# A change to a kernel

A Trainium2 kernel in raw Bass. Each change is traced through the code before it is run; then its result is given, and at the end why.

## The inputs

From the reference program:

~~~python
D_MODEL = 1024
BATCH = 1
SEQ = 512
DEPTH = 2
CTX_LEN = 256
GRID_W = 64
N_MOD = 6
RMS_EPS = 1e-6
NEG_INF = -1e30
D_POOL = D_MODEL // 2
POOL_WINDOWS = (2, 4, 8, 16)
D_POOL_GROUP = D_POOL // len(POOL_WINDOWS)
NA_HEAD_DIM = 64
D_NA = D_MODEL - D_POOL
NA_HEADS = D_NA // NA_HEAD_DIM
WIN_R = 8
WIN_C = 16
D_IN_EVEN = D_POOL + 3 * D_NA
RW_HEAD = 64
RW_HEADS = D_MODEL // RW_HEAD
DECAY_LORA = 64
AAA_LORA = 64
GATE_LORA = 128
GN_EPS = 64e-5
D_FF = 4 * D_MODEL
MEM_LEN = 256
HEAD_DIM = 64
N_CONV_GROUPS = 6
CONV_CH = N_CONV_GROUPS * HEAD_DIM
CONV_WIDTH = 31
N_Q_HEADS = 6
N_KV_HEADS = 2
SWA_Q = N_Q_HEADS * HEAD_DIM
SWA_KV = N_KV_HEADS * HEAD_DIM
WINDOW = 128
BLOCK = 128
N_MEM_HEADS = 4
MEM_W = N_MEM_HEADS * HEAD_DIM
D_MIX = CONV_CH + SWA_Q + MEM_W
D_IN = 2 * CONV_CH + SWA_Q + 2 * SWA_KV + MEM_W
D_FF_2 = 2816
ROPE_THETA = 10000.0
EPS = 1e-6
_drawn_inputs = setup_inputs
def setup_inputs(seed=0):
    out = dict(first_inputs(seed))
    for name, value in second_inputs(seed + 1).items():
        if name != "x":
            out[name + "_2"] = value
    return out
def setup_inputs(seed=0):
    import zlib
    import numpy as np
    out = dict(_drawn_inputs(seed))
    spreads = {}
    factors = {'ev_rpb': 8.0,
     'rw_w1': 8.0,
     'rw_w2': 8.0,
     'rw_a0': 3.79,
     'rw_a1': 4.809,
     'rw_a2': 4.802,
     'rw_kk': 3.08,
     'rw_lnb': 8.0,
     'ffn1_norm_2': 4.893,
     'mix_norm_2': 4.823,
     'conv_b_2': 2.883,
     'conv_ln_g_2': 4.988,
     'conv_ln_b_2': 5.543,
     'swa_q_norm_2': 8.0,
     'swa_k_norm_2': 8.0,
     'swa_sinks_2': 50.472,
     'mem_norm_2': 8.0,
     'mem_q_norm_2': 8.0,
     'mem_k_norm_2': 8.0,
     'ffn2_norm_2': 5.398}
    for name, (base, spread) in spreads.items():
        noise = np.random.default_rng([zlib.crc32(name.encode()), seed]).standard_normal(out[name].shape)
        drawn = base * np.exp(spread * noise) if base else spread * noise
        out[name] = jnp.asarray(drawn.astype(out[name].dtype))
    for name, factor in factors.items():
        out[name] = (out[name] * factor).astype(out[name].dtype)
    return out
~~~

## The kernel

This version passes the check below. Parts that the changes do not touch are left out, as marked.

~~~python
from collections import defaultdict
from contextlib import ExitStack
import numpy as np
import concourse.bass as bass
from concourse import mybir
P = 128
D = 1024
KD = D // P
LAT = 512
CTX = 256
TOK = LAT + CTX
FF1 = 4096
# ... lines 13 to 15 left out
C = 64
# ... lines 17 to 25 left out
LEVELS = 6
# ... lines 27 to 56 left out
def pack_panels(a):
    panels = []
    def add(w):
        rows, cols = w.shape
        full = np.zeros((KD * P, COLS), np.float32)
        full[:rows, :cols] = w
# ... lines 63 to 91 left out
    second = np.concatenate([a["rw_w2"][0].reshape(P, D), a["rw_a2"][0].reshape(P, D), a["rw_g2"][0]], 1)
    panels.append(np.concatenate([second, np.zeros((P, PANEL - 3 * D), np.float32)], 1).reshape(P, KD, COLS))
# ... lines 94 to 163 left out
CONST_PARTS = (("ident", P), ("head_ones", P), ("rotate", P), ("gram_mask", 2 * 2 * C),
               ("level", (LEVELS - 1) * C), ("level_t", (LEVELS - 1) * C), ("ident2", C), ("pool_edge", 2 * 15), ("inv_freq", 1),
# ... lines 166 to 171 left out
def pack_constants():
# ... lines 173 to 179 left out
    same = p[:, None] // C == p[None, :] // C
    half = C // 2
    first = p[None, :] % C < half
    put("rotate", np.where(same & first & (p[:, None] == p[None, :] + half), -1.0, 0.0)
        + np.where(same & ~first & (p[:, None] == p[None, :] - half), 1.0, 0.0))
# ... lines 185 to 187 left out
    for j in range(LEVELS - 1):
        m = 1 << j
        levels.append((s // m % 2 == 1) & (t // m == s // m - 1))
    levels_t = [(t // (1 << j) % 2 == 1) & (s // (1 << j) == t // (1 << j) - 1) for j in range(LEVELS - 1)]
    put("level", np.concatenate(levels, 1))
# ... lines 193 to 199 left out
    put("inv_freq", (10000.0 ** (-(2 * (p % half)).astype(np.float32) / C)).astype(np.float32)[:, None])
# ... lines 201 to 215 left out
def build_program(nc, panels, vecs, consts, x_in, c_in, mem_in, pool_w, bias, pos, window_in, out, x_save):
    npanels = panels.shape[0]
    with ExitStack() as ctx:
# ... lines 219 to 221 left out
        def sem(name):
            if name not in sems:
                sems[name] = ctx.enter_context(nc.semaphore(name))
            return sems[name]
# ... lines 226 to 237 left out
        ps = ctx.enter_context(nc.psum_tensor("ps", [P, 8, 512], F32))
# ... lines 239 to 301 left out
        def left_block(w, rows, cols):
            return w[:, QUARTER[rows], SIDE[cols]]
# ... lines 304 to 406 left out
        ITEMS = 8
# ... lines 408 to 444 left out
        GROUPS, SIZE = 3, 4
        state = sb("state", [P, 2, 2, C])
        omka = sb("omka", [P, KD])
        w_sb = sb("w", [P, 2, C])
        token_stat = w_sb[:, 1, 0:TOK // P]
        chunk_decay = sb("chunk_decay", [P, 2, CHUNKS, 2])
        RUN = CTX
        reset_mask, v_turned = reset[:, 0:RUN], reset[:, RUN:RUN + LAT]
        state_sum = sb("state_sum", [P, 2, C])
        soft = state_sum[:, 0, 0:16]
        BLOCK = CHUNKS * C
        LAT_CHUNKS = LAT // C
        KR = 2 * LAT + CTX
        bk = [area(Y0 + d * 2 * BLOCK, CHUNKS // 2, 4, C) for d in range(2)]
        kr_at = [[Y0 + 4 * BLOCK + (2 * par + d) * KR for d in range(2)] for par in range(2)]
        kr_lat = [[area(o, LAT_CHUNKS, 2, C) for o in pair] for pair in kr_at]
        kr_ctx = [[area(o + 2 * LAT, CTX_CHUNKS, C) for o in pair] for pair in kr_at]
        F0 = Y0 + 4 * BLOCK + 4 * KR
        f_kk = area(F0, CHUNKS, C)
        f_b = [area(F0 + (1 + d) * TOK, CHUNKS, C) for d in range(2)]
        f_k = [area(F0 + (3 + d) * TOK, CHUNKS, C) for d in range(2)]
        f_inv = [area(RING0 + d * TOK, CHUNKS, C) for d in range(2)]
        f_inc = area(RING0 + 2 * TOK, CHUNKS, C)
        SETS0 = RING0 + 3 * TOK
        SET = 2 * SIZE * (2 * P + 2 * C)
        bkn, uv, xt, bv = [], [], [], []
        for par in range(2):
            o = SETS0 + par * SET
            bkn.append([area(o + d * SIZE * P, SIZE, P) for d in range(2)])
            uv.append([area(o + (2 + d) * SIZE * P, SIZE // 2, 2, P) for d in range(2)])
            xt.append([area(o + 4 * SIZE * P + d * SIZE * C, SIZE // 2, 2, C) for d in range(2)])
            bv.append(area(o + 4 * SIZE * P + 2 * SIZE * C, 2, 2, SIZE // 2, C))
        CG0 = SETS0 + 2 * SET
        couple = [area(CG0 + d * 6 * SIZE * C, 3, 2, SIZE, C) for d in range(2)]
        X1 = CG0 + 12 * SIZE * C
        x_sb = [area(o, SIZE // 2, 2, C) for o in (F0 + 5 * TOK, X1)]
        lx_sb = [area(X1 + (1 + d) * SIZE * C, 2, SIZE // 2, C) for d in range(2)]
        assert F0 + 5 * TOK + SIZE * C == Y0 + 2 * UNIT and X1 + 3 * SIZE * C == RING0 + 3 * PANEL
        chunked = lambda f: f.rearrange("p (c t) -> p c t", t=C)
        E_HALF = float(np.exp(-0.5))
        def half(h):
            return slice(C * h, C * h + C)
        def first_chunk(d, g):
            return ((LAT_CHUNKS, 0, SIZE), (LAT_CHUNKS, SIZE, 0))[d][g]
        def places(d, g):
            for q in range(SIZE // 2):
                for e in range(2):
                    yield q, e, 1 - e, first_chunk(d, g) + 2 * q + e
        def place(d, g, s):
            l = s if d == 0 else SIZE - 1 - s
            return l // 2, l % 2, 1 - l % 2, first_chunk(d, g) + l
        def kk_part(par, d, c, h):
            return kr_lat[par][d][half(h), c, 0, :] if c < LAT_CHUNKS else kr_ctx[par][d][half(h), c - LAT_CHUNKS, :]
        def blocks(d):
            first, second = slice(C // 2 * d, C // 2 * d + C // 2), slice(C // 2 * (1 - d), C // 2 * (1 - d) + C // 2)
            return first, second
        def shifted(at, part):
            return slice(at + part.start, at + part.stop)
# ... lines 503 to 508 stand in the diff
            return x.rearrange("p a b -> p (a b)")
        def flat2(x):
            return x.rearrange("p a b c -> p (a b) c")
        def to_states(group):
            p, g = divmod(group, GROUPS)
            return (CHUNKS - 1) * p + SIZE * (g + 1) - (g == GROUPS - 1)
        def ys(group):
            p, g = divmod(group, GROUPS)
            return LAT_CHUNKS * p + SIZE * g
        LEVEL_STEPS = LEVELS - 1
        PREP_STEPS = 1 + 3 * LEVEL_STEPS
        SCAN_AT = (1, 2, 3, 5, 6, 7, 9, 10, 11, 13, 14, 15)
        RECIPS = 6
        FEATURES = (
            {1: [("square", 0, 0)], 3: [("norm", 0, 0)], 4: [("root", 0, 0)], 5: [("recip", 0, 0), ("lora", 0, 0)],
             6: [("recip", 0, 1), ("lora", 0, 1)], 7: [("recip", 0, 2), ("lora", 1, 0)], 8: [("recip", 0, 3), ("lora", 1, 1)],
             9: [("recip", 0, 4), ("rate_k", 0, 0)], 10: [("recip", 0, 5), ("rate_k", 1, 0)], 11: [("kk", 0, 0), ("run", 0, 0)],
             12: [("run", 0, 1), ("run", 0, 2)], 13: [("run", 1, 0), ("exp", 0, 0)], 14: [("run", 1, 1)], 15: [("run", 1, 2)]},
            {1: [("key", 0, 0)], 2: [("rate", 0, 0)], 3: [("kr", 0, 0)], 4: [("kr", 0, 1)], 5: [("kr", 0, 2)],
             6: [("exp", 1, 0)]},
            {1: [("key", 1, 0)], 2: [("rate", 1, 0)], 3: [("kr", 1, 0)], 4: [("kr", 1, 1)], 5: [("kr", 1, 2)],
             6: [("k_sum", 0, 0)], 7: [("bonus", 0, 0)], 9: [("bk", 0, 0)], 10: [("bk", 0, 1)], 12: [("bk", 1, 0)],
             13: [("bk", 1, 1)]})
        READOUT = {1: "centre", 4: "turn", 5: "bonus", 6: "var", 7: "root", 8: "recip0", 9: "recip1", 10: "recip2",
                   11: "recip3", 12: "scale", 13: "shift", 14: "gate"}
        def rwkv_steps(e):
            for slot in FEATURES:
                for k in sorted(slot):
                    for what, d, i in slot[k]:
                        e["feature"](0, what, d, i)
            groups = GROUPS * PAIRS
            for t in range(groups + 1):
                for k in range(PREP_STEPS):
                    if t < groups:
                        e["prep"](t, 0, k)
                    if t > 0 and k in SCAN_AT:
                        s, part = divmod(SCAN_AT.index(k), 3)
                        e["scan"](t - 1, s, part)
                    if t < groups:
                        e["prep"](t, 1, k)
                    for what, d, i in FEATURES[t % GROUPS].get(k, ()):
                        if t // GROUPS + 1 < PAIRS:
                            e["feature"](t // GROUPS + 1, what, d, i)
                    if t % GROUPS == 1 and t > GROUPS and k in READOUT:
                        e["readout"](t // GROUPS - 1, READOUT[k])
            for k in sorted(READOUT):
                e["readout"](PAIRS - 1, READOUT[k])
        def lora_count(p, d, i):
            return 8 * p + 4 * d + 2 * i
        def misc_banks():
            plan, last = {}, [None, None]
            def use(key, signal, value):
                b = len(plan) % 2
                plan[key] = (4 + b, last[b])
                last[b] = (signal, value)
            def prep(t, d, k):
                if k == 0:
                    use(("small", t, d), f"x_ready{d}", LEVEL_STEPS * t + 1)
                elif k == 2:
                    use(("turned", t, d), f"bkn_ready{d}", t + 1)
# ... lines 569 to 632 left out
            def more(name, k=1):
                n[name] += k
                return n[name]
            def one(name):
                n[name] += 1
                return 1
# ... lines 639 to 718 left out
        def _(pool):
# ... lines 720 to 757 left out
            def tables():
                pool.wait_ge(sem("x_chunk"), 4 * KD)
                pool.dma_start(pos_i.bitcast(I32), pos).then_inc(sem("pos"), 16)
                pool.dma_start(window, window_in).then_inc(sem("pos"), 16)
# ... lines 762 to 769 left out
        def _(pe):
# ... lines 771 to 793 left out
            def rows(w, lo, width, src, tok, cols, ready=None):
# ... lines 795 to 806 left out
                ins.then_inc(sem("row"), one("row"))
# ... lines 808 to 858 left out
            def even_in():
# ... lines 860 to 865 left out
                rows(panel(), 0, 512, H, range(TOK // P), 0)
# ... lines 867 to 873 left out
            def attention(pairs, l):
# ... lines 875 to 892 left out
                for i in range(len(pairs) + 2):
                    if i < len(pairs):
                        pair = pairs[i]
                        for part in ("biased", "raw"):
                            if pair[part] is not None:
# ... lines 898 to 900 left out
                                for h in range(2):
                                    ins = pe.matmul(ps[:, bank + h, 0:pair[part].shape[1]], pair["q"][half(h)],
                                                    pair[part][half(h)], start=True, stop=True)
# ... lines 904 to 913 left out
                    if i >= 2:
# ... lines 915 to 920 left out
                        for t in range(w // P):
                            for h in range(2):
                                ins = pe.matmul(ps[half(h), 7, 0:P], pairs[j]["values"][h][t], turned_tile(j, h, w, t),
# ... lines 924 to 997 left out
            def seven(w, src, total):
                q = more("seven") - 1
                product(1, w, src, total)
                first = n["tile"]
                product(2, w, src, total)
                pe.wait_ge(sem("tile_free"), first)
# ... lines 1004 to 1039 left out
            def odd_in():
# ... lines 1041 to 1061 left out
                for _ in range(2):
                    rows(panel(), 0, COLS, MIX, range(TOK // P), 0, ready=ready)
# ... lines 1064 to 1071 left out
                pe.wait_ge(sem("lora"), more("lora", 3))
                if n["norm"] > 0:
                    pe.wait_ge(sem("var"), n["norm"])
            def misc(*key):
                bank, free = MISC[key]
                if free:
                    pe.wait_ge(sem(free[0]), free[1])
                return bank
            def prep(t, d, k):
                p, g = divmod(t, GROUPS)
                par, lat = t % 2, g > 0
                if k == 0:
                    if g == 0:
                        pe.wait_ge(sem(f"keys{d}"), p + 1)
                        pe.wait_ge(sem("decayed"), 2 * p + d + 1)
                    bank = misc("small", t, d)
                    for q, e, pos, c in places(d, g):
                        o = (2 * q + pos) * C
                        for h in range(2):
                            ins = pe.matmul(ps[half(h), bank, o:o + C], bk[d][half(h), c // 2, 2 * e + pos, :],
                                            kk_part(p % 2, d, c, h), start=True, stop=True)
                    ins.then_inc(sem(f"small{d}"), one(f"small{d}"))
                    if t > 0:
                        pe.wait_ge(sem(f"z_ready{d}"), (LEVELS * t))
                    for q, e, pos, c in places(d, g):
                        o = (2 * q + pos) * 2 * C
                        for h in range(2):
                            right = flat(kr_lat[p % 2][d][half(h), c, :, :]) if lat else kk_part(p % 2, d, c, h)
                            ins = pe.matmul(ps[:, 2 * d + h, o:o + (2 * C if lat else C)],
                                            flat(bk[d][half(h), c // 2, 2 * e:2 * e + 2, :]), right, start=True, stop=True)
                    ins.then_inc(sem(f"big{d}"), one(f"big{d}"))
                elif k == 1:
                    pe.wait_ge(sem(f"z_ready{d}"), LEVELS * t + 1)
                    bank, _ = MISC[("small", t, d)]
                    turn_inverse(t, d, ps[:, bank, 2 * P:4 * P])
                    pe.wait_ge(sem(f"couple{d}"), t + 1)
                    pe.wait_ge(sem(f"v_ready{d}"), t + 1)
                    for q, e, pos, c in places(d, g):
                        rows = half(1 - pos)
                        for h in range(2):
                            ins = pe.matmul(ps[half(h), 2 * d + pos, q * C:(q + 1) * C], couple[d][rows, 0, h, 2 * q + pos, :],
                                            uv[par][d][rows, q, e, half(h)], start=True, stop=True)
                    ins.then_inc(sem(f"values{d}"), one(f"values{d}"))
                else:
                    level, part = divmod(k - 2, 3)
                    if part == 0:
                        pe.wait_ge(sem(f"x_ready{d}"), LEVEL_STEPS * t + level + 1)
                        if level == 0:
                            pe.wait_ge(sem(f"bv_ready{d}"), t + 1)
                        left_product(t, d, level)
                        if level == 0:
                            bank = misc("turned", t, d)
                            for q, e, pos, c in places(d, g):
                                l = 2 * q + e
                                ins = pe.transpose(ps[:, bank, l * P:(l + 1) * P], flat(bk[d][:, c // 2, 2 * e:2 * e + 2, :]), ident)
                            ins.then_inc(sem(f"turned{d}"), one(f"turned{d}"))
# ... lines 1128 to 1136 stand in the diff
                ins.then_inc(sem(f"x_turned{d}"), one(f"x_turned{d}"))
            def left_product(t, d, level):
                first, second = blocks(d)
                for q in range(SIZE // 2):
                    for pos in range(2):
                        for h in range(2):
                            left, right = couple[d][:, 0, h, 2 * q + pos, :], x_sb[d][:, q, h, :]
                            if level < LEVEL_STEPS - 1:
                                ins = pe.matmul(ps[half(h), 2 * d + pos, q * C:(q + 1) * C], left[half(pos), :], right[half(pos), :],
                                                start=True, stop=True)
                            else:
                                rows = shifted(C * pos, first)
# ... lines 1149 to 1154 stand in the diff
                    for pos in range(2):
                        i = 2 * q + pos
                        for h in range(2):
                            left, right = lx_sb[d][:, pos, q, :], xt[t % 2][d][:, q, pos, :]
                            if level < LEVEL_STEPS - 1:
                                ins = pe.matmul(ps[half(h), 2 * d, 2 * P + i * C:2 * P + (i + 1) * C], left[half(h), :],
                                                right[half(h), :], start=True, stop=True)
                            else:
                                rows = shifted(C * h, second)
                                ins = pe.matmul(ps[shifted(C * h, first), 2 * d, 2 * P + i * C // 2:2 * P + (i + 1) * C // 2],
                                                left[rows, 0:C // 2], right[rows, second], start=True, stop=True)
                ins.then_inc(sem(f"z{d}"), one(f"z{d}"))
            def scan(t, s, part):
                p, g = divmod(t, GROUPS)
                par, step = t % 2, CHUNKS * p + SIZE * g + s
                buf = step % 2
                if part == 0:
                    pe.wait_ge(sem("state"), step + 1)
                    for d in range(2):
                        q, e, pos, c = place(d, g, s)
                        for h in range(2):
                            ins = pe.matmul(ps[half(h), 6, d * C:(d + 1) * C], kk_part(p % 2, d, c, h), state[half(h), buf, d, :],
                                            start=True, stop=True)
                    ins.then_inc(sem("from_state"), one("from_state"))
                elif part == 1:
                    pe.wait_ge(sem("residual"), step + 1)
                    for d in range(2):
                        if s == 0:
                            pe.wait_ge(sem(f"z_ready{d}"), LEVELS * (t + 1))
                        q, e, pos, c = place(d, g, s)
                        for h in range(2):
                            ins = pe.matmul(ps[half(pos), 6 + h, (4 + d) * C:(5 + d) * C], xt[par][d][half(h), q, pos, :],
                                            w_sb[half(h), d, :], start=True, stop=True)
                    ins.then_inc(sem("solved"), one("solved"))
                else:
                    pe.wait_ge(sem("update"), step + 1)
                    if s == 0:
                        for d in range(2):
                            pe.wait_ge(sem(f"bkn_ready{d}"), t + 1)
                    if s < SIZE - 1 or g < GROUPS - 1:
                        for d in range(2):
                            q, e, pos, c = place(d, g, s)
                            for h in range(2):
                                ins = pe.matmul(ps[half(h), 6, (2 + d) * C:(3 + d) * C], bkn[par][d][:, 2 * q + e, half(h)],
                                                uv[par][d][:, q, e, half(h)], start=True, stop=True)
                        ins.then_inc(sem("to_state"), one("to_state"))
                    if g > 0:
                        for d in range(2):
                            q, e, pos, c = place(d, g, s)
                            for h in range(2):
                                pe.matmul(ps[half(h), 7, d * C:(d + 1) * C], state[half(h), buf, d, :],
                                          kr_lat[p % 2][d][half(h), c, 1, :], start=True, stop=False)
                            for h in range(2):
                                ins = pe.matmul(ps[half(h), 7, d * C:(d + 1) * C], uv[par][d][:, q, e, half(h)],
                                                couple[d][:, 1 + par, h, 2 * q + pos, :], start=False, stop=True)
                        ins.then_inc(sem("y"), one("y"))
            def feature(p, what, d, i):
                for j, (a, b) in enumerate(SEG2):
# ... lines 1213 to 1217 left out
                    elif what == "lora":
                        bank = misc("lora", p, d, i, j)
                        pe.matmul(ps[:, bank, 0:b - a], lora2[half(d), i, p * P:(p + 1) * P], (decay_in, a_in)[i][half(d), a:b],
# ... lines 1221 to 1242 left out
            def mix_in(l):
# ... lines 1244 to 1251 left out
                for s in range(MIX_STEPS):
# ... lines 1253 to 1256 left out
                    else:
                        rows(w, 0, P, H, [s % 4], 0)
# ... lines 1259 to 1284 left out
        def _(act):
# ... lines 1286 to 1502 left out
                        else:
                            copy_first(corner["21"] if g else corner_of(Y, part)["21"])
                            if (which, g, part) == (0, 0, 0):
                                root(mem_r)
                    elif kind == "up":
                        for c in range(2):
                            act.wait_ge(sem("tile_free"), n["tile"] + 1)
                            act.activation(sig[:, c, :], hidden2[0][:, c, :], ACT.Sigmoid).then_inc(
                                sem("sigmoid"), one("sigmoid"))
                            n["tile"] += 2
                            if (l, which, c) == (0, 0, 0):
                                tables()
                    else:
                        n["tile"] += 4
            def odd_in():
                base = n["tile"]
                n["tile"] += 14 + 5 + CHUNKS + 8
                act.wait_ge(sem("mix"), 6 * KD)
                act.wait_ge(sem("tile_free"), base + 14 + 5)
                act.activation(decay_in, square[:, 0, :], ACT.Tanh).then_inc(sem("lora"), one("lora"))
                act.copy(a_in, square[:, 1, :]).then_inc(sem("lora"), one("lora"))
                act.activation(gate_in, rstd[:, 0:LAT], ACT.Sigmoid).then_inc(sem("lora"), one("lora"))
                act.wait_ge(sem("lora"), 3)
            def prep(t, d, k):
                p, g = divmod(t, GROUPS)
                par = t % 2
                if k == 0:
                    if t > 1:
                        done = ("y", ys(t - 2)) if (t - 2) % GROUPS else ("to_state", to_states(t - 2))
                        act.wait_ge(sem(done[0]), done[1])
                    unit = ccol("ident2", 0, C).unsqueeze(1).broadcast_to([P, SIZE, C])
                    act.copy(flat2(xt[par][d]), unit).then_inc(sem(f"unit{d}"), one(f"unit{d}"))
                    tile0 = first_chunk(d, g) // 2
                    for e in range(2):
                        ins = act.copy(uv[par][d][half(e), :, e, :], V[half(e), tile0:tile0 + SIZE // 2, p * P:(p + 1) * P])
                    ins.then_inc(sem(f"v_ready{d}"), one(f"v_ready{d}"))
                elif k == 1:
                    bank, _ = MISC[("small", t, d)]
                    x_copy(d, ps[:, bank, 2 * P:4 * P])
                    act.wait_ge(sem(f"values{d}"), t + 1)
                    act.copy(bv[par][:, d, :, :, :].rearrange("p a b c -> p a (b c)"), both_banks(d)[:, :, 0:P]).then_inc(
                        sem(f"bv_ready{d}"), one(f"bv_ready{d}"))
                else:
                    level, part = divmod(k - 2, 3)
                    if part == 0:
                        act.wait_ge(sem(f"lx{d}"), LEVEL_STEPS * t + level + 1)
                        if level < LEVEL_STEPS - 1:
                            ins = act.copy(lx_sb[d].rearrange("p a b c -> p a (b c)"), both_banks(d)[:, :, 0:P])
                        else:
                            _, second = blocks(d)
                            for h in range(2):
                                rows = shifted(C * h, second)
                                ins = act.copy(lx_sb[d][rows, :, :, 0:C // 2],
                                               both_banks(d)[rows, :, 0:C].rearrange("p a (b c) -> p a b c", b=2))
                        ins.then_inc(sem(f"lx_ready{d}"), one(f"lx_ready{d}"))
                    elif part == 1:
                        if level == 0:
# ... lines 1560 to 1569 stand in the diff
                if part == 1:
                    act.wait_ge(sem("solved"), CHUNKS * p + SIZE * g + s + 1)
                    for d in range(2):
                        q, e, pos, c = place(d, g, s)
                        ins = act.copy(uv[t % 2][d][half(pos), q, e, :].rearrange("p (h v) -> p h v", h=2),
                                       ps[half(pos), 6:8, (4 + d) * C:(5 + d) * C])
                    ins.then_inc(sem("update"), one("update"))
            def feature(p, what, d, i):
                if what == "square":
                    if p == 0:
                        act.wait_ge(sem("entered"), 1)
                    for a, b in SEG2:
                        act.activation(square[:, 0, a:b], K[:, p, a:b], ACT.Square, scale=vcol("kk", p)).then_inc(
                            sem("key_square"), one("key_square"))
                elif what == "root":
                    act.wait_ge(sem("key_norm_read"), 2 * p + 2)
                    act.activation(rstd[:, :], rstd[:, :], ACT.Sqrt).then_inc(sem("key_root"), one("key_root"))
                elif what == "lora":
                    if p > 0:
                        act.wait_ge(sem(f"keys{d}"), p)
                    dest = flat((f_inv, f_b)[i][d])
                    for j, (a, b) in enumerate(SEG2):
                        bank, _ = MISC[("lora", p, d, i, j)]
                        act.wait_ge(sem("lora_pe"), lora_count(p, d, i) + j + 1)
                        act.activation(dest[:, a:b], ps[:, bank, 0:b - a], ACT.Sigmoid, bias=vcol(f"{'wa'[i]}0{d}", p)).then_inc(
                            sem("lora_act"), one("lora_act"))
                elif what == "rate_k":
                    act.wait_ge(sem("lora_act"), lora_count(p, d, 1) + 2)
                    act.activation(flat(f_k[d]), flat(f_b[d]), ACT.Identity, bias=omka[:, p:p + 1], scale=vcol("ka", p)).then_inc(
                        sem("rate_k"), one("rate_k"))
                elif what == "exp":
                    act.wait_ge(sem("running"), 6 * p + 3 * d + 3)
                    if 2 * p + d > 0:
                        act.wait_ge(sem("decayed"), 2 * p + d)
                    act.activation(f_inc, f_inv[d], ACT.Exp, scale=-E_HALF).then_inc(sem("exponents"), one("exponents"))
                    act.activation(f_inv[d], f_inv[d], ACT.Exp, scale=E_HALF).then_inc(sem("exponents"), one("exponents"))
            def readout(p, what):
                if what == "turn":
                    if p > 0:
                        act.wait_ge(sem("r_out"), p)
                    bank, _ = MISC[("turn", p)]
                    act.wait_ge(sem("ro_v"), p + 1)
                    act.copy(v_turned, ps[:, bank, :]).then_inc(sem("ro_turned"), one("ro_turned"))
                elif what == "bonus":
                    act.wait_ge(sem("ro_centred"), p + 1)
                    act.activation(square[:, 0, 0:LAT], y_pair, ACT.Square).then_inc(sem("ro_square"), one("ro_square"))
                elif what == "root":
                    act.wait_ge(sem("ro_var"), p + 1)
                    act.activation(rstd[:, 0:LAT], rstd[:, 0:LAT], ACT.Sqrt).then_inc(sem("ro_root"), one("ro_root"))
            def tables():
                act.wait_ge(sem("angle"), more("angle"))
                act.activation(rope[:, 1, :], rope_tmp[:, 0, :], ACT.Sin).then_inc(sem("sine"), one("sine"))
                act.activation(rope[:, 0, :], rope_tmp[:, 0, :], ACT.Sin, scale=0.5).then_inc(sem("sine"), one("sine"))
            def mix_in(l):
                base, first = ITEMS * l, n["tile"]
                taps = iter(range(TAPS))
                for s in range(MIX_STEPS):
# ... lines 1627 to 1635 left out
                    if s < CONV_TILES and s % 2 == 1:
                        act.wait_ge(sem("tile_done"), first + 4 + s + 1)
                        act.activation(conv_y[:, s // 2, :], ps[:, (first + 4 + s) % 4, :], ACT.Sigmoid).then_inc(
                            sem("sigmoid"), one("sigmoid"))
                    for it in HEAD_ITEMS.get(s, ()):
                        act.wait_ge(sem("tile_free"), first + it + 1 if it < 2 else first + 4 + CONV_TILES + it - 2 + 1)
# ... lines 1642 to 1645 left out
                    for _ in range(POOL_TAPS.get(s, 0)):
                        tap = next(taps)
                        if tap == 0:
                            act.wait_ge(sem("tile_free"), first + 4 + 2 * POOL_CHANNEL + 2)
# ... lines 1650 to 1663 left out
        def _(dve):
# ... lines 1665 to 1715 left out
                dve.wait_ge(sem("row"), more("row"))
# ... lines 1717 to 1893 left out
            def add_up(c, a, b, first):
                bank = tile()[:, 0:b - a]
                if first:
# ... lines 1897 to 2004 left out
            def right_sums(after, names):
# ... lines 2006 to 2008 left out
                block = lambda rows, cols: left_block(src, rows, cols)
# ... lines 2010 to 2177 left out
            def odd_in():
# ... lines 2179 to 2188 left out
                    settle(dve.tensor_tensor(near[:, 1:TOK - 1], H[:, c, 0:TOK - 2], H[:, c, 2:TOK], ALU.add))
                    dve.tensor_copy(near[:, 0:LAT + 1:LAT], H[:, c, 1:LAT + 2:LAT])
                    settle(dve.tensor_copy(near[:, LAT - 1:TOK:CTX], H[:, c, LAT - 2:TOK - 1:CTX]))
                    settle(dve.scalar_tensor_tensor(near, near, 0.5, H[:, c, :], ALU.mult, ALU.subtract))
                    mix_chunk(2, MIX, TOK, c)
                def mix(mu, dest, hi):
                    for c in range(KD):
                        mix_chunk(mu, dest, hi, c)
                def raw(dest, segs):
                    for a, b in segs:
                        dve.tensor_copy(dest[:, a:b], tile()[:, 0:b - a]).then_inc(sem("tile_free"), one("tile_free"))
                copies(K, range(2), SEG2)
                for j, (a, b) in enumerate(SEG2):
                    dve.wait_ge(sem("wide_done"), j + 1)
                    dve.tensor_copy(K[:, 2, a:b], ps[:, WIDE + j, 0:b - a])
                dve.wait_ge(sem("x_saved"), 16)
                mix(1, MIX2, TOK)
                copies(K, range(3, 8), SEG2)
                mix(4, MIX, TOK)
                raw(square[:, 0, :], SEG2)
                mix(5, MIX2, LAT)
                raw(square[:, 1, :], SEG2)
                mix(3, MIX, TOK)
                raw(rstd[:, :], SEG1)
                dve.wait_ge(sem("mix"), n["mix"])
                mix(0, XX, LAT)
                for half_d in range(2):
                    for t in range(TOK // P):
                        dve.tensor_copy(V[:, t, half_d * COLS:(half_d + 1) * COLS], tile()).then_inc(
                            sem("tile_free"), one("tile_free"))
                dve.wait_ge(sem("mix"), n["mix"])
                copies(R, range(8), SEG1)
                dve.wait_ge(sem("tile_free"), n["tile_free"])
                settle(dve.memset(reset_mask, 1.0))
                settle(dve.memset(chunked(reset_mask)[:, :, 0:1], 0.0))
                dve.wait_ge(sem("lora"), 3)
                dve.tensor_copy(stat[:, 15:16], reset[:, 0:1]).then_inc(sem("entered"), one("entered"))
            def each_chunk(m, count):
                return m.unsqueeze(1).broadcast_to([m.shape[0], count, m.shape[1]])
            def prep(t, d, k):
                p, g = divmod(t, GROUPS)
                par = t % 2
                z = flat2(xt[par][d])
                if k == 0:
                    bank, _ = MISC[("small", t, d)]
                    dve.wait_ge(sem(f"unit{d}"), t + 1)
                    dve.wait_ge(sem(f"small{d}"), t + 1)
                    dve.copy_predicated(z, level_mask(d, 0), chunked(ps[:, bank, 0:2 * P])).then_inc(
                        sem(f"z_ready{d}"), one(f"z_ready{d}"))
                    dve.wait_ge(sem(f"big{d}"), t + 1)
                    mask = ccol("gram_mask", 2 * C * d, 2 * C)
                    for h in range(2):
                        raw = ps[:, 2 * d + h, :].rearrange("p (c k t) -> p c k t", k=2, t=C)
                        if g > 0:
                            dest = couple[d][:, 0:2 + par:1 + par, h, :, :].rearrange("p k c t -> p c k t")
                            m = mask.rearrange("p (k t) -> p k t", k=2).unsqueeze(1).broadcast_to([P, SIZE, 2, C])
                            ins = dve.tensor_tensor(dest, raw, m, ALU.mult)
                        else:
                            ins = dve.tensor_tensor(couple[d][:, 0, h, :, :], raw[:, :, 0, :], each_chunk(mask[:, 0:C], SIZE), ALU.mult)
                    ins.then_inc(sem(f"couple{d}"), one(f"couple{d}"))
                elif k > 2 and (k - 2) % 3 == 1:
# ... lines 2250 to 2255 stand in the diff
                        for h in range(2):
                            rows = shifted(C * h, first)
                            ins = dve.tensor_copy(z[rows, :, second],
                                                  ps[rows, 2 * d, 2 * P:3 * P].rearrange("p (c t) -> p c t", t=C // 2))
                    ins.then_inc(sem(f"z_ready{d}"), one(f"z_ready{d}"))
            def scan(t, s, part):
                p, g = divmod(t, GROUPS)
                par, at = t % 2, SIZE * g + s
                step = CHUNKS * p + at
                buf = step % 2
                if part == 0:
                    if at == 0:
                        dve.memset(state[:, buf, :, :], 0.0).then_inc(sem("state"), one("state"))
                    if s == 0:
                        for d in range(2):
                            dve.wait_ge(sem(f"bv_ready{d}"), t + 1)
                    i0, i1 = ((d * 2 + pos) * 2 + q for d in range(2) for q, e, pos, c in (place(d, g, s),))
                    each = bv[par].rearrange("p a b c t -> p (a b c) t")[:, i0:i1 + 1:i1 - i0, :]
                    dve.wait_ge(sem("from_state"), step + 1)
                    dve.tensor_tensor(w_sb[:, :, :], chunked(ps[:, 6, 0:P]), each, ALU.add).then_inc(
                        sem("residual"), one("residual"))
                elif part == 2:
                    if at < CHUNKS - 1:
                        dve.wait_ge(sem("state"), step + 1)
                        dve.wait_ge(sem("to_state"), more("to_state"))
                        total = state_sum[:, :, :]
                        settle(dve.tensor_tensor(total, chunked(ps[:, 6, P:2 * P]), state[:, buf, :, :], ALU.add))
                        decay = chunk_decay[:, p % 2, at, :].unsqueeze(2).broadcast_to([P, 2, C])
                        dve.tensor_tensor(state[:, 1 - buf, :, :], total, decay, ALU.mult).then_inc(sem("state"), one("state"))
                    if g > 0:
                        c0, c1 = (place(d, g, s)[3] for d in range(2))
                        y, raw = chunked(y_pair), chunked(ps[:, 7, 0:P])
                        dve.wait_ge(sem("y"), more("y"))
                        if g == 1:
                            dve.tensor_copy(y[:, c0:c1 + 1:c1 - c0, :], raw).then_inc(sem("y_read"), one("y_read"))
                        else:
                            dve.wait_ge(sem("y_read"), n["y_read"])
                            y = y[:, c1:c0 + 1:c0 - c1, :]
                            dve.tensor_tensor(y, y, raw[:, ::-1, :], ALU.add).then_inc(sem("y_read"), one("y_read"))
            def feature(p, what, d, i):
                if what == "norm":
                    for j, (a, b) in enumerate(SEG2):
                        bank, _ = MISC[("norm", p, j)]
                        dve.wait_ge(sem("key_norm"), 2 * p + j + 1)
                        dve.tensor_scalar(rstd[:, a:b], ps[:, bank, 0:b - a], 1e-24, None, ALU.max).then_inc(
                            sem("key_norm_read"), one("key_norm_read"))
                elif what == "recip":
                    dve.wait_ge(sem("key_root"), p + 1)
                    r = rstd[:, i * TOK // RECIPS:(i + 1) * TOK // RECIPS]
                    settle(dve.reciprocal(r, r))
                elif what == "kk":
                    settle(dve.scalar_tensor_tensor(flat(f_kk), K[:, p, :], vcol("kk", p), rstd[:, :], ALU.mult, ALU.mult))
                elif what == "run":
                    dve.wait_ge(sem("lora_act"), lora_count(p, d, 0) + 2)
                    line = flat(f_inv[d])[:, i * RUN:(i + 1) * RUN]
                    if d == 1:
                        line = line[:, ::-1]
                    dve.tensor_tensor_scan(line, reset_mask, line, 0.0, ALU.mult, ALU.add).then_inc(
                        sem("running"), one("running"))
                elif what == "key":
                    dve.wait_ge(sem("rate_k"), 2 * p + d + 1)
                    settle(dve.tensor_tensor(flat(f_k[d]), flat(f_k[d]), K[:, p, :], ALU.mult))
                elif what == "rate":
                    settle(dve.scalar_tensor_tensor(f_b[d], f_kk, -1.0, f_b[d], ALU.mult, ALU.mult))
                elif what == "kr":
# ... lines 2321 to 2336 left out
                    else:
                        dve.tensor_tensor(kr_lat[p % 2][d][:, :, 1, :], chunked(R[:, p, :]), f_inc[:, lat, :], ALU.mult).then_inc(
# ... lines 2339 to 2385 left out
            def tables():
                dve.wait_ge(sem("pos"), 32)
                ang, turns = rope_tmp[:, 0, :], rope_tmp[:, 1, :]
                two_pi = 2 * np.pi
                first = 6.28125
                second = float(np.float32(np.round((two_pi - first) * 2 ** 19) / 2 ** 19))
                third = two_pi - first - second
# ... lines 2393 to 2397 left out
                for part in (first, second, third):
# ... lines 2399 to 2476 left out
def kernel(**inputs):
# ... lines 2478 to 2484 left out
    arrays = dict(
# ... lines 2486 to 2491 left out
        pos=_np.repeat(a["positions_2"].astype(_np.int32).reshape(1, LAT), P, 0),
# ... lines 2493 to 2502 left out
~~~

## The check

Each version is built for the chip and then run in the instruction-level simulator with its race detector on. The run must end, and the outputs must be finite and agree with the reference within bounds. A version can fail by a data race, a semaphore race, a deadlock, NaN or inf, wrong values, a read of memory that it has not written, or a refusal by the build. The simulator fills memory that was never written with NaN and refuses most reads of bytes that still belong to an earlier tile.

## Change 1, to the kernel above

~~~diff
--- before.py
+++ after.py
@@ -503,6 +503,8 @@
         def level_mask(d, level):
             m = ccol("level_t" if d == 0 else "level", C * level, C).bitcast(I32)
             return m.unsqueeze(1).broadcast_to([P, SIZE, C])
+        def level_mask_turned(d, level):
+            return level_mask(1 - d, level)
         def both_banks(d):
             return ps[:, 2 * d:2 * d + 2, :]
         def flat(x):
@@ -1128,9 +1130,8 @@
                     elif part == 1:
                         pe.wait_ge(sem(f"lx_ready{d}"), LEVEL_STEPS * t + level + 1)
                         right_product(t, d, level)
-                    else:
-                        pe.wait_ge(sem(f"z_ready{d}"), LEVELS * t + level + 2)
-                        turn_inverse(t, d, ps[:, 2 * d + 1, 2 * P:4 * P])
+                        if level < LEVEL_STEPS - 1:
+                            right_turned(t, d)
             def turn_inverse(t, d, dest):
                 for q in range(SIZE // 2):
                     ins = pe.transpose(dest[:, q * P:(q + 1) * P], flat(xt[t % 2][d][:, q, :, :]), ident)
@@ -1149,6 +1150,13 @@
                                 ins = pe.matmul(ps[shifted(C * h, second), 2 * d + pos, q * C // 2:(q + 1) * C // 2],
                                                 left[rows, second], right[rows, first], start=True, stop=True)
                 ins.then_inc(sem(f"lx{d}"), one(f"lx{d}"))
+            def right_turned(t, d):
+                for q in range(SIZE // 2):
+                    for pos in range(2):
+                        for h in range(2):
+                            ins = pe.matmul(ps[half(pos), 2 * d + 1, 2 * P + (2 * q + h) * C:2 * P + (2 * q + h + 1) * C],
+                                            xt[t % 2][d][half(h), q, pos, :], lx_sb[d][half(h), pos, q, :], start=True, stop=True)
+                ins.then_inc(sem(f"x_turned{d}"), one(f"x_turned{d}"))
             def right_product(t, d, level):
                 first, second = blocks(d)
                 for q in range(SIZE // 2):
@@ -1560,10 +1568,8 @@
                             bank, _ = MISC[("turned", t, d)]
                             act.wait_ge(sem(f"turned{d}"), t + 1)
                             act.copy(flat(bkn[par][d]), ps[:, bank, :]).then_inc(sem(f"bkn_ready{d}"), one(f"bkn_ready{d}"))
-                    else:
-                        x_copy(d, ps[:, 2 * d + 1, 2 * P:4 * P])
             def x_copy(d, src):
-                act.wait_ge(sem(f"x_turned{d}"), more(f"x_turned{d}"))
+                act.wait_ge(sem(f"x_turned{d}"), more(f"x_turned{d}", LEVEL_STEPS) - LEVEL_STEPS + 1)
                 act.copy(x_sb[d].rearrange("p a b c -> p (a b c)"), src).then_inc(sem(f"x_ready{d}"), one(f"x_ready{d}"))
             def scan(t, s, part):
                 p, g = divmod(t, GROUPS)
@@ -2250,6 +2256,10 @@
                     level = (k - 2) // 3
                     dve.wait_ge(sem(f"z{d}"), LEVEL_STEPS * t + level + 1)
                     if level < LEVEL_STEPS - 1:
+                        dve.wait_ge(sem(f"x_turned{d}"), LEVEL_STEPS * t + level + 2)
+                        dve.copy_predicated(flat2(x_sb[d]), level_mask_turned(d, level + 1),
+                                            chunked(ps[:, 2 * d + 1, 2 * P:4 * P])).then_inc(
+                            sem(f"x_ready{d}"), one(f"x_ready{d}"))
                         ins = dve.copy_predicated(z, level_mask(d, level + 1), chunked(ps[:, 2 * d, 2 * P:4 * P]))
                     else:
                         first, second = blocks(d)
~~~

### Trace

1. The hunks, in diff order.
 - `level_mask_turned(d, level)` returns `level_mask(1 - d, level)`.
 - PE `prep`: part 2 (wait on `z_ready{d}`, then `turn_inverse` into bank `2d+1`) is removed. `right_turned` is issued after `right_product` at part 1 for levels 0 to 3.
 - `right_turned`: eight matmuls from `xt` and `lx_sb` into bank `2d+1`, columns 256:512, then `x_turned{d}` +1.
 - ACT: the part 2 `x_copy` is gone. The remaining `x_copy` counts `x_turned` in strides of 5.
 - DVE: at part 1 of levels 0 to 3 it waits on `x_turned`, does a `copy_predicated` into `x_sb[d]` with `x_ready{d}` +1, and then does the old `copy_predicated` into `z`.

2. Is the new product the right matrix? `right_product` puts `lx_sb[half(h),pos,q]`^T · `xt[half(h),q,pos]` at partitions half(h), column block 2q+pos. `right_turned` swaps the operands, giving the transpose at partitions half(pos), column block 2q+h. `x_sb[d][:, q, h, :]` is read as `right[half(pos), :]` in `left_product`, and `turn_inverse` likewise put (pos,t) on partitions and (h,row) on columns. The layouts agree, since `flat2(x_sb[d])` has block 2q+h.

3. Is the mask transposed correctly? `levels` has s//m odd with t//m = s//m−1; `levels_t` exchanges s and t. `1 - d` therefore picks the transposed mask. Shapes are [128,4,64] for destination, mask and `chunked(ps[..., 256:512])`. One tensor input is PSUM, the mask is SBUF; the old z update has the same operand kinds, and all operands start at partition 0. The initial `x_sb` comes whole from `x_copy` at k=1, so the predicated write lands on written bytes. The arithmetic is sound.

4. Do the counts of `x_turned` agree? `PREP_STEPS` = 16, so k runs to 15 and level 4 has parts 0 and 1 only. Per t, PE adds 1 at k=1 and 4 from `right_turned`: 5. ACT's `more(...,5) - 5 + 1` gives 5t+1: 1, 6, 11. DVE waits on 5t+level+2: for t=0, 2 to 5; for t=1, 7 to 10. Every value is reached.

5. Do the counts of `x_ready` agree, with two engines now adding to it? ACT makes 5t+1, DVE makes 5t+2 to 5t+5. PE's level wait is `LEVEL_STEPS * t + level + 1`, i.e. 5t+1 to 5t+5. DVE's first increment needs `x_turned` 5t+2, which PE raises after its wait on `x_ready` 5t+1, so it follows ACT's. ACT's next, 5(t+1)+1, needs PE's turn, which waits on `z_ready` 6(t+1)+1, raised by DVE later in its queue. The increments are ordered. The bank plan's `LEVEL_STEPS * t + 1` still names ACT's copy.

6. Can DVE overwrite operands PE still reads? `z` and `x_sb` are written after DVE waits on both `z{d}` and `x_turned{d}`. The latter is raised by the last matmul of `right_turned`, and MATMULs complete in program order. `left_product`, which reads `x_sb`, was issued earlier still. That direction is closed.

7. Which ordering went with the removed block? `pe.wait_ge(sem(f"z_ready{d}"), LEVELS * t + level + 2)` was the wait making PE see the z update of each level. The next `left_product` formerly waited on `x_ready`, which ACT raised after the turn, itself after that `z_ready` wait. The question is whether anything replaces it.

8. Take t=0, d=0, level 0. At k=3 DVE passes `z0` ≥ 1 and `x_turned0` ≥ 2, then runs A: `copy_predicated` into `x_sb[0]`, which raises `x_ready0` to 2 on completion. Then it runs B: `copy_predicated(z, ..., chunked(ps[:, 0, 256:512]))`, which reads bank 0, writes `xt[0][0]`, and raises `z_ready0` to 2. The increment to 2 on `x_ready0` belongs to A and says nothing of B.

9. PE at k=5, level 1: `pe.wait_ge(sem("x_ready0"), 2)` passes on A. No `bv_ready` wait applies, since level is not 0. `left_product` writes `ps[half(h), 0 + pos, q*C:...]`: banks 0 and 1, columns 0:128, all four quadrants. B is reading bank 0 then. Columns differ, but the Trainium skill's PSUM page says a TensorE write and a VectorE read in one bank and quadrant collide, whichever columns they touch. Nothing orders the pair.

10. Does another semaphore on the way carry B's completion? At t=0 the condition `t > 0` skips every scan. Between PE's k=3 and its k=5 for d=0 stands `prep(0,1,3)`, which waits on `lx_ready1`, raised by ACT from `lx1`, itself from PE. That chain does not include B. k=4 has no PE prep left. The features at k=3 and 4 are `norm` and `root`; their PE lines are not printed, but what is printed for them has DVE and ACT acting on `key_norm`. At later levels of t=0 the printed shape is the same.

11. The SBUF side: PE's k=6 `right_product` at level 1 reads `xt[0][0]`, written by B. Its wait is `lx_ready0` ≥ 2, from ACT after `lx0`, from `left_product`, from `x_ready0` ≥ 2, from A. The chain of these waits ends at A again, and by it alone the read-after-write is unordered. The only remaining PE waits on `z_ready` are k=0 (6t), k=1 (6t+1) and the scan (6(t+1)), none of them between levels. DVE's queue order does not help the `left_product` of step 9, because A, which raises `x_ready0`, comes before B.

12. Remaining places: `right_turned` writes bank `2d+1` after ACT's lx read (`lx_ready`), and DVE reads it only after `x_turned`; closed. The last level uses `x_ready` 5t+5 and meets the same gap against level 3's z update. No wait lacks an increment, so no deadlock appears.

13. The algebra, masks and counts hold. The removed `z_ready` wait is not replaced: `x_ready` is raised before the z update, leaving that update unordered with PE's next writes to bank `2d`. The bank conflict is met first, at t=0, level 1. The forecast is a data race; wrong values could only follow from it.

Verdict before the run: it fails with a data race (chance of passing: 4 in 100).

### Result

The version failed with a data race.

~~~text
PsumBankConflict: PSUM bank conflict (core 0): PE WRITE(ps) and the earlier PE WRITE(ps) both use PSUM bank 1, partitions 0-31, and nothing orders them: the earlier instruction is PE instruction #3149 and engine PE is only synchronized with PE instructions through #3124. PSUM collision: two Tensor Engine matmuls from different row tiles (stationary operands at SBUF partitions 0 and 64, tiling mode 64x64) write the same PSUM bank quadrant (partitions 0-63 and 0-63) without ordering. The PE array runs different row tiles of one tiling mode concurrently; on trn2 this is NRT error 1004 (PSUM_COLLISION) at 4 or more fp32 columns per matmul and silently wrong sums at 1-2 columns.
Prior Instruction I-4609 :  PE Matmult out=[dt.float32@ps_set+768:[[4096, 64], [1, 64]]] in=[dt.float32@arena_set+42496:[[47104, 64], [1, 64]], dt.float32@arena_set+35072:[[47104, 64], [1, 64]]] start_tensor_calc=True stop_tensor_calc=True tile_size=(64, 64) tile_position=(0, 0) 
Current Instruction I-4610 :  PE Matmult out=[dt.float32@ps_set+832:[[4096, 64], [1, 64]]] in=[dt.float32@arena_set+3057152:[[47104, 64], [1, 64]], dt.float32@arena_set+3049728:[[47104, 64], [1, 64]]] start_tensor_calc=True stop_tensor_calc=True tile_size=(64, 64) tile_position=(64, 0) 
~~~

## Trying a fix

Prior I-4609 writes `ps_set+768` from row tile (0, 0), current I-4610 writes `ps_set+832` from (64, 0). They are `right_turned` at d=0, q=0, pos=0, h=0 and 1: columns 256 and 320 of bank 1, partitions 0-63. There the operand rows are `half(h)` but the output rows `half(pos)`, so both row tiles write one bank quadrant; `right_product` uses `half(h)` for both. PE queue order does not separate row tiles. A repair can have PE wait for the h=0 matmuls before the h=1 ones; splitting banks alone would meet `right_product` in bank `2d`. Separately, steps 8 to 10 hold: `x_ready` does not cover the later z update, so the removed `z_ready` wait can return before `left_product`.

~~~diff
--- before.py
+++ after.py
@@ -1119,4 +1119,5 @@
                     if part == 0:
                         pe.wait_ge(sem(f"x_ready{d}"), LEVEL_STEPS * t + level + 1)
+                        pe.wait_ge(sem(f"z_ready{d}"), LEVELS * t + level + 1)
                         if level == 0:
                             pe.wait_ge(sem(f"bv_ready{d}"), t + 1)
@@ -1152,7 +1153,10 @@
                 ins.then_inc(sem(f"lx{d}"), one(f"lx{d}"))
             def right_turned(t, d):
-                for q in range(SIZE // 2):
-                    for pos in range(2):
-                        for h in range(2):
+                for h in range(2):
+                    if h == 1:
+                        ins.then_inc(sem("turned_row"), one("turned_row"))
+                        pe.wait_ge(sem("turned_row"), n["turned_row"])
+                    for q in range(SIZE // 2):
+                        for pos in range(2):
                             ins = pe.matmul(ps[half(pos), 2 * d + 1, 2 * P + (2 * q + h) * C:2 * P + (2 * q + h + 1) * C],
                                             xt[t % 2][d][half(h), q, pos, :], lx_sb[d][half(h), pos, q, :], start=True, stop=True)
~~~

The wait puts all four h=0 matmuls before the h=1 ones. The next writer of bank `2d+1` already follows `x_turned` through DVE's `x_ready`. The z wait asks for 6t+level+1, which DVE reaches at k=0 for level 0 and after each update later, so no deadlock follows. The risks are one more semaphore, whose total likely fits, and an ordering fault in unprinted lines. Both look small against the two closed gaps. Chance of passing: 87 in 100.

The patched version passed the check.

The run confirms that with both hunks no unordered pair is left for the check; the patched version was not run on a chip. The `turned_row` wait cures the reported fault and gives up the overlap of the two row tiles inside `right_turned`. The `z_ready` wait mends a gap that the printed code shows, but no run tested that hunk alone, so its need is not proven. PE's `lora` feature at k=5 takes a bank through `misc`, and its wait is left out. If that wait is for `key_norm_read`, which DVE raises at k=3 after B, it orders B before the k=6 read; it comes too late for the `left_product` of step 9. No other printed place needs mending.

## Why change 1 failed

The rule, from the Trainium skill's PSUM page and the message: different row tiles of one tiling mode run concurrently and may not write one bank quadrant unordered; program order on the PE does not help. The removed part 2 call of `turn_inverse` transposed all 128 partitions through `ident`, so it had no second row tile. At 64 columns the message gives error 1004 on trn2, so a run on a chip is harmed.

The trace in hindsight. Right outcome, wrong cause. Steps 7 to 11 decided it, on a PE–DVE pair the message does not name. Step 13 is false: "The bank conflict is met first, at t=0, level 1"; the reported pair is two PE writes inside `right_turned`, likely at level 0, before any predicated `x_sb` update. Step 12's "closed" for the writes of `right_turned` is false too: steps 2 and 12 passed `right_turned` without comparing row tiles and output banks. Step 11's "unordered" holds only for the chain it lists: ACT's `root` at k=4 waits for `key_norm_read`, which DVE raises at k=3 after B, before ACT raises `lx_ready0` to 2. The counts hold on recounting. The missing `z_ready` order stands in the failing code, but no run reported it; the patched version puts that wait back before `left_product`.

To carry over. When a matmul's operands are swapped, list for each instruction its row tile (operand start partition) against its output bank and partitions: two row tiles of one tiling mode may share a bank quadrant only with a wait or an explicit drain between them.
